# A change to a kernel

A Trainium2 kernel in Tile for eight cores. Each change is traced through the code before it is run; then its result is given, and at the end why.

## The inputs

From the reference program:

~~~python
D_MODEL = 1024
BATCH = 1
SEQ = 256
DEPTH = 1
GRID_W = 64
CTX_LEN = 256
N_MIXERS = 2
N_HEADS = 16
HEAD_DIM = D_MODEL // N_HEADS
NA_MAX_ROWS = 8
NA_COLS = 16
POOL_SIZES = (2, 4, 8, 16)
N_POOL_GROUPS = len(POOL_SIZES)
POOL_GROUP_DIM = D_MODEL // N_POOL_GROUPS
N_EXPERTS = 32
TOP_K = 4
D_EXPERT = D_MODEL
SWIGLU_LIMIT = 7.0
SWIGLU_ALPHA = 1.702
RMS_EPS = 1e-6
N_ATTN_LAYERS = (DEPTH + N_MIXERS - 1) // N_MIXERS
N_POOL_LAYERS = DEPTH // N_MIXERS
kernel_name = 'hybrid_natten_pool_moe_dit'
_drawn_inputs = setup_float32
def setup_float32(seed: int = 0) -> dict:
    key = jax.random.key(0)
    ks = jax.random.split(key, 20)
    f32 = jnp.float32
    D = D_MODEL
    nrm = lambda k, shape, s: jax.random.normal(k, shape, f32) * s
    return {
        'x': nrm(ks[0], (BATCH, SEQ, D), 1.0),
        'c': nrm(ks[1], (BATCH, D), 1.0),
        'ctx': nrm(ks[2], (BATCH, CTX_LEN, D), 1.0),
        'c_ctx': nrm(ks[3], (D,), 1.0),
        'ada_w': nrm(ks[4], (DEPTH, D, 6 * D), 0.5 * D ** -0.5),
        'ada_b': nrm(ks[5], (DEPTH, 6 * D), 0.02),
        'norm_g': 1.0 + nrm(ks[6], (DEPTH, 4, D), 0.05),
        'na_w_qkv': nrm(ks[7], (N_ATTN_LAYERS, D, 3 * D), D ** -0.5),
        'na_w_o': nrm(ks[8], (N_ATTN_LAYERS, D, D), D ** -0.5),
        'na_rpb': nrm(ks[9], (N_ATTN_LAYERS, N_HEADS, 2 * NA_MAX_ROWS - 1, 2 * NA_COLS - 1), 0.1),
        'pool_w': nrm(ks[10], (N_POOL_LAYERS, N_POOL_GROUPS, POOL_GROUP_DIM, POOL_GROUP_DIM), POOL_GROUP_DIM ** -0.5),
        'pool_b': nrm(ks[11], (N_POOL_LAYERS, N_POOL_GROUPS, POOL_GROUP_DIM), 0.02),
        'pool_scale': 1.0 + nrm(ks[12], (N_POOL_LAYERS, D), 0.1),
        'moe_w_router': nrm(ks[13], (DEPTH, D, N_EXPERTS), D ** -0.5),
        'moe_b_router': nrm(ks[14], (DEPTH, N_EXPERTS), 0.01),
        'moe_w_up': nrm(ks[15], (DEPTH, N_EXPERTS, D, 2 * D_EXPERT), D ** -0.5),
        'moe_b_up': nrm(ks[16], (DEPTH, N_EXPERTS, 2 * D_EXPERT), 0.02),
        'moe_w_down': nrm(ks[17], (DEPTH, N_EXPERTS, D_EXPERT, D), D_EXPERT ** -0.5),
        'moe_b_down': nrm(ks[18], (DEPTH, N_EXPERTS, D), 0.02),
    }
def setup_float32(seed=0):
    import zlib
    import numpy as np
    out = dict(_drawn_inputs(seed))
    spreads = {}
    factors = {'na_rpb': 4.332, 'moe_b_up': 8.0, 'moe_b_down': 8.0, 'moe_b_router': 2.778}
    for name, (base, spread) in spreads.items():
        noise = np.random.default_rng([zlib.crc32(name.encode()), seed]).standard_normal(out[name].shape)
        drawn = base * np.exp(spread * noise) if base else spread * noise
        out[name] = __import__('jax').numpy.asarray(drawn.astype(out[name].dtype))
    for name, factor in factors.items():
        out[name] = (out[name] * factor).astype(out[name].dtype)
    return out
def setup_inputs():
    return {k: jnp.asarray(v).astype(jnp.bfloat16) for k, v in setup_float32(0).items()}
~~~

## The kernel

This version passes the check below.

~~~python
import contextlib
import concourse.bass as bass
from concourse import mybir
from concourse.masks import make_identity
BF = mybir.dt.bfloat16
F32 = mybir.dt.float32
I32 = mybir.dt.int32
ALU = mybir.AluOpType
ACT = mybir.ActivationFunctionType
AX = mybir.AxisListType
G8 = [list(range(8))]
EPS = 1e-6
NEG = -30000.0
def input_shard_spec():
    A = ("core_a", "core_b", "hbm")
    return {
        "c": (None, A),
        "c_ctx": (A,),
        "ada_w": (None, A, None),
        "na_w_o": (None, A, None),
        "na_rpb": (None, A, None, None),
        "moe_w_up": (None, A, None, None),
        "moe_b_up": (None, A, None),
        "moe_w_down": (None, A, None, None),
        "moe_b_down": (None, A, None),
    }
def kernel(tc, ins, outs):
    nc = tc.nc
    out = outs[0]
    V, S, P, PE, SP = nc.vector, nc.scalar, nc.gpsimd, nc.tensor, nc.sync
    def dram(ap, off, pat):
        return bass.AP(ap, off, pat)
    big = []
    def load(dst, src):
        i = SP.dma_start(out=dst, in_=src)
        if len(big) >= 3:
            tc.add_manual_dep(
                i.ins,
                big[-3].ins.name,
                mybir.DependencyInfo(mybir.DependencyClass.Sync, mybir.DependencyReason.DATA),
                reason="load pacing",
            )
        big.append(i)
    def exchange(stream, *moves, **how):
        with tc.collective(replica_groups=G8, shared_outs=[m[0] for m in moves], sems=1, stream=stream) as cc:
            (recv,) = cc.sems
            inc = 0
            for o, i, form, pat, sizes in moves:
                inc += cc.remote_dma_broadcast_einops(o, i, remote_sem=recv, sizes=sizes, **{form: pat})
            cc.wait_inc(recv, inc, acquire=[m[0] for m in moves])
    with (
        tc.sbuf_pool(name="cst", bufs=1) as cst,
        tc.sbuf_pool(name="wts", bufs=14) as wts,
        tc.psum_pool(name="ps", bufs=1) as ps,
        contextlib.ExitStack() as st,
    ):
        at = st.enter_context(tc.sbuf_pool(name="at", bufs=1))
        pid = SP.partition_id()
        cc_in = at.tile([128, 2], BF, name="cc_in")
        S.dma_start(out=cc_in[:, 0:1], in_=ins["c"].rearrange("o p -> p o"))
        S.dma_start(out=cc_in[:, 1:2], in_=ins["c_ctx"].rearrange("(p o) -> p o", o=1))
        ada = at.tile([128, 6144], BF, name="ada")
        load(ada[:, 0:2048], ins["ada_w"][0, :, 0:2048])
        rows = at.tile([128, 2, 128], BF, name="rows")
        S.dma_start(out=rows[0:48, 0], in_=ins["ada_b"][0].rearrange("(k p) -> k p", p=128))
        S.dma_start(out=rows[48:80, 0], in_=ins["norm_g"][0].rearrange("g (k p) -> (g k) p", p=128))
        S.dma_start(out=rows[0:64, 1], in_=ins["moe_b_up"][0].rearrange("e (h p) -> (e h) p", p=128))
        xt = at.tile([128, 4, 1024], BF, name="xt")
        load(xt[:, 0:2], ins["x"][0].rearrange("(t p) d -> p t d", p=128))
        load(xt[:, 2:4], ins["ctx"][0].rearrange("(t p) d -> p t d", p=128))
        wqkv = at.tile([128, 8, 3, 128], BF, name="wqkv")
        wq_src = ins["na_w_qkv"][0].rearrange("(k p) (s h) -> p k s h", p=128, s=3)
        for s3 in (1, 0, 2):
            load(wqkv[:, :, s3], wq_src[:, :, s3, bass.ds(pid * 128, 128)])
        rpb = ins["na_rpb"]
        bias = at.tile([128, 2, 6, 64], BF, name="bias")
        for r2 in range(2):
            for h in range(2):
                SP.dma_start(
                    out=bias[64 - 64 * r2 : 128 - 64 * r2, h],
                    in_=dram(rpb, h * 465 + (5 - r2) * 31 - 48, [[1, 64], [31, 6], [1, 64]]),
                )
        wo = at.tile([128, 1024], BF, name="wo")
        load(wo[:], ins["na_w_o"][0])
        load(ada[:, 2048:4096], ins["ada_w"][0, :, 2048:4096])
        load(ada[:, 4096:6144], ins["ada_w"][0, :, 4096:6144])
        x0 = cst.tile([128, 256], BF, name="x0")
        for h in range(2):
            SP.dma_start(
                out=x0[64 * h : 64 * h + 64],
                in_=ins["x"][0, bass.ds(pid * 32, 32), 512 * h : 512 * h + 512].rearrange("t (c f) -> t c f", c=2),
            )
        wr = at.tile([128, 8, 32], BF, name="wr")
        SP.dma_start(out=wr[:], in_=ins["moe_w_router"][0].rearrange("(k p) e -> p k e", p=128))
        br = at.tile([32, 32], BF, name="br")
        SP.dma_start(out=br[:], in_=dram(ins["moe_b_router"], 0, [[0, 32], [1, 32]]))
        bd = cst.tile([4, 1024], BF, name="bd")
        SP.dma_start(out=bd[:], in_=ins["moe_b_down"][0])
        wup = [[None] * 4 for _ in range(4)]
        wdn = [[None] * 2 for _ in range(4)]
        for e in range(4):
            us = ins["moe_w_up"][0, e].rearrange("(k p) (s n) -> p k s n", p=128, s=2)
            dsrc = ins["moe_w_down"][0, e].rearrange("(k p) n -> p k n", p=128)
            for q in range(4):
                t = wts.tile([128, 8, 2, 256], BF, name="w", tag="w")
                for s2 in range(2):
                    load(t[:, :, s2], us[:, :, s2, 256 * q : 256 * q + 256])
                wup[e][q] = t
            for hf in range(2):
                t = wts.tile([128, 8, 512], BF, name="w2", tag="w")
                for s2 in range(2):
                    o = 512 * hf + 256 * s2
                    load(t[:, :, 256 * s2 : 256 * s2 + 256], dsrc[:, :, o : o + 256])
                wdn[e][hf] = t
        identf = cst.tile([128, 128], F32, name="identf")
        make_identity(nc, identf[:])
        ident = cst.tile([128, 128], BF, name="ident")
        V.tensor_copy(ident[:], identf[:])
        flip = at.tile([128, 128], BF, name="flip")
        V.memset(flip[:], 0.0)
        P.affine_select(out=flip[:], in_=flip[:], compare_op=ALU.not_equal, fill=1.0, base=-127, pattern=[[1, 128]], channel_multiplier=1)
        tsel = at.tile([128, 32], F32, name="tsel")
        V.tensor_reduce(out=tsel[:], in_=identf[:].rearrange("p (h t c) -> p t h c", h=2, c=2), axis=AX.XY, op=ALU.add)
        bs = cst.tile([128, 2, 32, 2], F32, name="bs")
        for h in range(2):
            V.tensor_copy(bs[:, h], tsel[:].unsqueeze(2).broadcast_to([128, 32, 2]))
        trep = at.tile([128, 4, 32], F32, name="trep")
        V.tensor_copy(trep[:], tsel[:].unsqueeze(1).broadcast_to([128, 4, 32]))
        bsv = bs[:].rearrange("p h t c -> p (h t c)")
        ustr = cst.tile([128, 128], BF, name="ustr")
        V.memset(ustr[:], 1.0)
        P.affine_select(out=ustr[:], in_=ustr[:], compare_op=ALU.is_gt, fill=0.0, base=0, pattern=[[1, 128]], channel_multiplier=-1)
        ones = cst.tile([128, 128], BF, name="ones")
        V.memset(ones[:], 1.0)
        iota1 = cst.tile([128, 256], BF, name="iota1")
        P.iota(iota1[:], pattern=[[1, 256]], base=1, channel_multiplier=0, allow_small_or_imprecise_dtypes=True)
        mhalf = cst.tile([128, 4], F32, name="mhalf")
        V.memset(mhalf[:], -0.5)
        epst = cst.tile([128, 1], F32, name="epst")
        V.memset(epst[:], EPS)
        kTz = at.tile([128, 2, 512], BF, name="kTz")
        v1 = at.tile([128, 4, 2, 65], BF, name="v1")
        V.memset(v1[:, :, :, 64], 1.0)
        for h in range(2):
            V.memset(kTz[64 - 64 * h : 128 - 64 * h, h], 0.0)
        sgs = [cst.tile([128, 2, 256], BF, name=f"sg{i}") for i in range(2)]
        lis = [cst.tile([128, 2, 256], BF, name=f"li{i}") for i in range(2)]
        for i in range(2):
            V.memset(sgs[i][:], 0.0)
            V.memset(lis[i][:], 0.0)
        def rstd(dst, src):
            V.tensor_scalar(dst, src, 1.0 / 1024, EPS, ALU.mult, ALU.add)
            P.tensor_tensor(dst, dst, mhalf[:, 0 : dst.shape[1]], ALU.pow)
        ce = at.tile([128, 2], F32, name="ce")
        S.activation(ce[:], cc_in[:], ACT.Exp, scale=-1.0)
        V.tensor_scalar(ce[:], ce[:], 1.0, None, ALU.add)
        V.reciprocal(ce[:], ce[:])
        V.tensor_tensor(ce[:], ce[:], cc_in[:], ALU.mult)
        cs = at.tile([128, 2, 2], BF, name="cs")
        V.tensor_copy(cs[:, :, 0], ce[:])
        V.tensor_tensor(cs[:, :, 1], ce[:], cs[:, :, 0], ALU.subtract)
        pm1 = ps.tile([128, 16, 2, 2], F32, name="pm1", tag="b", bufs=2)
        for b in range(16):
            PE.matmul(pm1[:, b].rearrange("p v l -> p (v l)"), lhsT=ada[:, 128 * b : 128 * b + 128], rhs=cs[:].rearrange("p v l -> p (v l)"), start=True, stop=True)
        m1 = at.tile([128, 16, 2], F32, name="m1")
        V.tensor_reduce(out=m1[:], in_=pm1[:], axis=AX.X, op=ALU.add)
        m1g = at.tile([128, 8, 32], F32, name="m1g")
        exchange("m1", (m1g[:], m1[:].rearrange("p b v -> p (b v)"), "repeat", "R p f -> S p R f", {}))
        for r2 in range(2):
            bv = bias[64 * r2 : 64 * r2 + 64].rearrange("p h j n -> p (h j) n")
            P.affine_select(out=bv[:, :, 0:48], in_=bv[:, :, 0:48], compare_op=ALU.is_ge, fill=NEG, base=-55, pattern=[[0, 12], [1, 48]], channel_multiplier=1)
            P.affine_select(out=bv[:, :, 16:64], in_=bv[:, :, 16:64], compare_op=ALU.is_ge, fill=NEG, base=54, pattern=[[0, 12], [-1, 48]], channel_multiplier=-1)
        colp = ps.tile([128, 2, 128], BF, name="colp", tag="b", bufs=2)
        PE.transpose(colp[:, 0, 0:80], rows[0:80, 0], ident[0:80, 0:80])
        PE.transpose(colp[:, 1, 0:64], rows[0:64, 1], ident[0:64, 0:64])
        col = cst.tile([128, 80], F32, name="col")
        V.tensor_copy(col[:], colp[:, 0, 0:80])
        bup = cst.tile([128, 4, 16], F32, name="bup")
        V.tensor_copy(bup[:].rearrange("p e h -> p (e h)"), colp[:, 1, 0:64])
        bl1 = cst.tile([128, 4, 8], F32, name="bl1")
        V.tensor_scalar(bl1[:], bup[:, :, 8:16], 1.0, None, ALU.add)
        ab = col[:, 0:48].rearrange("p (v k) -> p v k", k=8)
        ng = col[:, 48:80].rearrange("p (g k) -> p g k", k=8)
        ga = at.tile([128, 8], F32, name="ga")
        V.scalar_tensor_tensor(out=ga[:], in0=ab[:, 1], scalar=1.0, in1=ng[:, 0], op0=ALU.add, op1=ALU.mult)
        ss = at.tile([128, 4], F32, name="ss")
        rs = at.tile([128, 4], F32, name="rs")
        for t2 in range(2):
            for t in (2 * t2, 2 * t2 + 1):
                sq = at.tile([128, 1024], BF, name="sq", bufs=2)
                if t % 2 == 0:
                    S.activation(sq[:], xt[:, t], ACT.Square, accum_out=ss[:, t : t + 1])
                else:
                    V.scalar_tensor_tensor(out=sq[:], in0=xt[:, t], scalar=1.0, in1=xt[:, t], op0=ALU.mult, op1=ALU.mult, accum_out=ss[:, t : t + 1])
            rstd(rs[:, 2 * t2 : 2 * t2 + 2], ss[:, 2 * t2 : 2 * t2 + 2])
            for t in (2 * t2, 2 * t2 + 1):
                V.tensor_scalar(xt[:, t], xt[:, t], rs[:, t : t + 1], None, ALU.mult)
        pmod = at.tile([128, 16, 2], F32, name="pmod")
        V.tensor_reduce(out=pmod[:].rearrange("p b v -> p (b v)"), in_=m1g[:].rearrange("p r f -> p f r"), axis=AX.X, op=ALU.add)
        Am = at.tile([128, 8, 2], F32, name="Am")
        Bm = at.tile([128, 8, 2], F32, name="Bm")
        V.tensor_tensor(Am[:], pmod[:, 8:16], ng[:, 0].unsqueeze(2).broadcast_to([128, 8, 2]), ALU.mult)
        V.tensor_tensor(Am[:], Am[:], ga[:].unsqueeze(2).broadcast_to([128, 8, 2]), ALU.add)
        V.tensor_tensor(Bm[:], pmod[:, 0:8], ab[:, 0].unsqueeze(2).broadcast_to([128, 8, 2]), ALU.add)
        hT = at.tile([128, 8, 512], BF, name="hT")
        for k in range(8):
            tp = ps.tile([128, 512], BF, name="tp", tag="a", bufs=4)
            for t in range(4):
                PE.transpose(tp[:, 128 * t : 128 * t + 128], xt[:, t, 128 * k : 128 * k + 128], ident[:])
            V.tensor_scalar(hT[:, k, 0:256], tp[:, 0:256], Am[:, k, 0:1], Bm[:, k, 0:1], ALU.mult, ALU.add)
            S.activation(hT[:, k, 256:512], tp[:, 256:512], ACT.Identity, scale=Am[:, k, 1:2], bias=Bm[:, k, 1:2])
        kps = ps.tile([128, 512], F32, name="kps", tag="c", bufs=2)
        qps = ps.tile([128, 256], F32, name="qps", tag="c", bufs=2)
        for k in range(8):
            PE.matmul(kps[:], lhsT=wqkv[:, k, 1], rhs=hT[:, k], start=k == 0, stop=k == 7)
            PE.matmul(qps[:], lhsT=wqkv[:, k, 0], rhs=hT[:, k, 0:256], start=k == 0, stop=k == 7)
        qT = at.tile([128, 256], BF, name="qT")
        S.activation(qT[:], qps[:], ACT.Copy, scale=0.125)
        V.tensor_copy(kTz[0:64, 0], kps[0:64])
        S.copy(kTz[64:128, 1], kps[64:128])
        vps = ps.tile([128, 4, 128], F32, name="vps", tag="b", bufs=2)
        units = [(0, 0), (1, 0), (0, 1), (1, 1)]
        nm = at.tile([128, 4], F32, name="nm")
        pT = at.tile([128, 4, 4, 128], BF, name="pT")
        oT = at.tile([128, 256], BF, name="oT")
        dgs = []
        for u, (h, qt) in enumerate(units):
            sp = ps.tile([128, 512], F32, name="sp", tag="a", bufs=4)
            bflat = bias[:, h, 2 - 2 * qt : 6 - 2 * qt].rearrange("p j n -> p (j n)")
            PE.matmul(sp[:], lhsT=qT[:, 128 * qt : 128 * qt + 128], rhs=kTz[:, h], start=True, stop=False)
            PE.matmul(sp[:, 0:256], lhsT=flip[:], rhs=bflat, start=False, stop=True)
            V.tensor_reduce(out=nm[:, u : u + 1], in_=sp[:], axis=AX.X, op=ALU.max, negate=True)
            dg = at.tile([128, 128], BF, name="dg", bufs=4)
            V.tensor_scalar(dg[:], ident[:], nm[:, u : u + 1], None, ALU.mult)
            dgs.append(dg)
        for t in range(4):
            for k in range(8):
                PE.matmul(vps[:, t], lhsT=hT[:, k, 128 * t : 128 * t + 128], rhs=wqkv[:, k, 2], start=k == 0, stop=k == 7)
        S.copy(v1[:, :, :, 0:64], vps[:].rearrange("p t (h d) -> p t h d", h=2))
        otp = ps.tile([128, 4, 65], F32, name="otp", tag="c", bufs=2)
        otT = ps.tile([128, 256], BF, name="otT", tag="c", bufs=2)
        ri = at.tile([128, 4], F32, name="ri")
        otm = at.tile([128, 2, 2, 64], BF, name="otm")
        for u, (h, qt) in enumerate(units):
            qs = slice(128 * qt, 128 * qt + 128)
            sT = ps.tile([128, 4, 128], F32, name="sT", tag="a", bufs=4)
            bflat = bias[:, h, 2 - 2 * qt : 6 - 2 * qt].rearrange("p j n -> p (j n)")
            for kt in range(4):
                PE.matmul(sT[:, kt], lhsT=kTz[:, h, 128 * kt : 128 * kt + 128], rhs=qT[:, qs], start=True, stop=False)
                if kt < 2:
                    PE.matmul(sT[:, kt], lhsT=bflat[:, 128 * kt : 128 * kt + 128], rhs=flip[:], start=False, stop=False)
                PE.matmul(sT[:, kt], lhsT=ones[:], rhs=dgs[u][:], start=False, stop=True)
            S.activation(pT[:, u], sT[:], ACT.Exp)
            for kt in range(4):
                PE.matmul(otp[:, u], lhsT=pT[:, u, kt], rhs=v1[:, kt, h], start=kt == 0, stop=kt == 3)
            V.reciprocal(ri[:, u : u + 1], otp[:, u, 64:65])
            V.tensor_scalar(otm[:, qt, h], otp[:, u, 0:64], ri[:, u : u + 1], None, ALU.mult)
            if h:
                PE.transpose(otT[:, qs], otm[:, qt].rearrange("p h d -> p (h d)"), ident[:])
                V.tensor_copy(oT[:, qs], otT[:, qs])
        pm2 = ps.tile([128, 32, 2], F32, name="pm2", tag="b", bufs=2)
        for b in range(32):
            PE.matmul(pm2[:, b], lhsT=ada[:, 2048 + 128 * b : 2176 + 128 * b], rhs=cs[:, 0], start=True, stop=True)
        m2 = at.tile([128, 32], F32, name="m2")
        V.tensor_reduce(out=m2[:], in_=pm2[:], axis=AX.X, op=ALU.add)
        m2g = at.tile([128, 8, 32], F32, name="m2g")
        exchange("m2", (m2g[:], m2[:], "repeat", "R p f -> S p R f", {}))
        mxa = at.tile([128, 8, 256], BF, name="mxa")
        oTv = oT[:].rearrange("p (t b) -> p b t", b=2)
        for hf in range(2):
            mxh = at.tile([128, 2, 512], BF, name="mxh", bufs=2)
            for b in range(2):
                mp = ps.tile([128, 512], F32, name="mp", tag="a", bufs=4)
                PE.matmul(mp[:], lhsT=oTv[:, b], rhs=wo[:, 512 * hf : 512 * hf + 512], start=True, stop=True)
                (V.tensor_copy if b else S.copy)(mxh[:, b], mp[:])
            exchange(f"mx{hf}", (mxa[64 * hf : 64 * hf + 64], mxh[:].rearrange("p b d -> p (b d)"), "rearrange", "R (S i) (j f) -> S (i j) R f", dict(i=16, j=4)))
        cv = at.tile([128, 4, 8], F32, name="cv")
        V.tensor_reduce(out=cv[:].rearrange("p v k -> p (v k)"), in_=m2g[:].rearrange("p r f -> p f r"), axis=AX.X, op=ALU.add)
        V.tensor_tensor(cv[:], cv[:], ab[:, 2:6], ALU.add)
        V.tensor_tensor(cv[:, 0], cv[:, 0], ng[:, 1], ALU.mult)
        V.scalar_tensor_tensor(out=cv[:, 2], in0=cv[:, 2], scalar=1.0, in1=ng[:, 2], op0=ALU.add, op1=ALU.mult)
        V.tensor_tensor(cv[:, 3], cv[:, 3], ng[:, 3], ALU.mult)
        ch = at.tile([128, 2, 4, 8], BF, name="ch")
        V.tensor_copy(ch[:, 0], cv[:])
        V.tensor_tensor(ch[:, 1], cv[:], ch[:, 0], ALU.subtract)
        lt = at.tile([128, 8, 2, 2, 32, 2], BF, name="lt")
        for h in range(2):
            for c2 in range(2):
                src = ch[:].rearrange("p l v (h c j) -> p (l v) h c j", h=2, c=2)[:, :, h, c2]
                (P if c2 else V).tensor_copy(lt[:, :, :, h, :, c2], src.unsqueeze(3).broadcast_to([128, 8, 2, 32]))
        md = cst.tile([128, 4, 256], F32, name="md")
        for v2 in range(2):
            mdp = ps.tile([128, 2, 2, 128], F32, name="mdp", tag="c", bufs=2)
            for v in range(2):
                for j in range(2):
                    for l in range(2):
                        PE.matmul(mdp[:, v, j], lhsT=lt[:, 4 * l + 2 * v2 + v, j].rearrange("p h t c -> p (h t c)"), rhs=ident[:], start=l == 0, stop=l == 1)
            S.copy(md[:, 2 * v2 : 2 * v2 + 2].rearrange("p v f -> p (v f)"), mdp[:].rearrange("p v j f -> p (v j f)"))
        clp = ps.tile([32, 32], F32, name="clp", tag="b", bufs=2)
        for k in range(8):
            for l in range(2):
                PE.matmul(clp[:], lhsT=ch[:, l, 1, k : k + 1].broadcast_to([128, 32]), rhs=wr[:, k], start=k == 0 and l == 0, stop=k == 7 and l == 1)
        cl = at.tile([32, 32], F32, name="cl")
        V.tensor_tensor(cl[:], clp[:], br[:], ALU.add)
        def slot_sum(src):
            o = ps.tile([128, 256], F32, name="slots", tag="b", bufs=2)
            for r in range(8):
                PE.matmul(o[:], lhsT=ident[:], rhs=src[:, r], start=r == 0, stop=r == 7)
            return o
        mxs = slot_sum(mxa)
        s1 = at.tile([128, 1], F32, name="s1")
        sqj = at.tile([128, 256], BF, name="sqj")
        S.activation(sqj[:], mxs[:], ACT.Square, accum_out=s1[:])
        p1 = ps.tile([128, 1], F32, name="p1", tag="c", bufs=2)
        PE.matmul(p1[:], lhsT=bsv, rhs=s1[:], start=True, stop=True)
        r1 = at.tile([128, 1], F32, name="r1")
        rstd(r1[:], p1[:])
        x1 = cst.tile([128, 256], F32, name="x1")
        V.scalar_tensor_tensor(out=x1[:], in0=mxs[:], scalar=r1[:], in1=md[:, 0], op0=ALU.mult, op1=ALU.mult)
        V.tensor_tensor(x1[:], x1[:], x0[:], ALU.add)
        s2 = at.tile([128, 1], F32, name="s2")
        S.activation(sqj[:], x1[:], ACT.Square, accum_out=s2[:])
        y = at.tile([128, 256], F32, name="y")
        V.tensor_tensor(y[:], x1[:], md[:, 2], ALU.mult)
        p2 = ps.tile([128, 2], F32, name="p2", tag="c", bufs=2)
        PE.matmul(p2[:, 0:1], lhsT=bsv, rhs=s2[:], start=True, stop=True)
        PE.matmul(p2[:, 1:2], lhsT=trep[:].rearrange("p a t -> p (a t)"), rhs=s2[:], start=True, stop=True)
        r2 = at.tile([128, 2], F32, name="r2")
        rstd(r2[:], p2[:])
        tp2 = ps.tile([128, 2, 128], F32, name="tp2", tag="a", bufs=4)
        for j in range(2):
            PE.transpose(tp2[:, j], y[:, 128 * j : 128 * j + 128], identf[:])
        yt = at.tile([128, 2, 2, 128], BF, name="yt")
        S.copy(yt[:, 0], tp2[:])
        V.tensor_tensor(yt[:, 1], tp2[:], yt[:, 0], ALU.subtract)
        lg = ps.tile([32, 32], F32, name="lg", tag="b", bufs=2)
        for l in range(2):
            for j in range(2):
                yv = yt[:, l, j].rearrange("p (h t c) -> p h c t", h=2, c=2)
                for h in range(2):
                    for c2 in range(2):
                        f, z = (l, j, h, c2) == (0, 0, 0, 0), (l, j, h, c2) == (1, 1, 1, 1)
                        PE.matmul(lg[:], lhsT=yv[:, h, c2], rhs=wr[:, 4 * h + 2 * c2 + j], start=f, stop=z)
        snd = cst.tile([128, 256], BF, name="snd")
        V.scalar_tensor_tensor(out=snd[:], in0=y[:], scalar=r2[:, 0:1], in1=md[:, 1], op0=ALU.mult, op1=ALU.add)
        ls = at.tile([32, 32], F32, name="ls")
        V.scalar_tensor_tensor(out=ls[:], in0=lg[:], scalar=r2[0:32, 1:2], in1=cl[:], op0=ALU.mult, op1=ALU.add)
        t8 = at.tile([32, 8], F32, name="t8")
        V.max(out=t8[:], in_=ls[:])
        nmx = at.tile([32, 1], F32, name="nmx")
        V.tensor_scalar(nmx[:], t8[:, 0:1], -1.0, None, ALU.mult)
        ex = at.tile([32, 32], F32, name="ex")
        S.activation(ex[:], ls[:], ACT.Exp, bias=nmx[:])
        eg = at.tile([32, 32], F32, name="eg")
        es = at.tile([32, 1], F32, name="es")
        V.scalar_tensor_tensor(out=eg[:], in0=ls[:], scalar=t8[:, 3:4], in1=ex[:], op0=ALU.is_ge, op1=ALU.mult, accum_out=es[:])
        V.reciprocal(es[:], es[:])
        gx = cst.tile([32, 32], F32, name="gx")
        V.tensor_scalar(gx[:], eg[:], es[:], None, ALU.mult)
        warm = cst.tile([32, 1], F32, name="warm")
        S.activation(warm[:], gx[:, 0:1], ACT.Silu)
        st.close()
        wk = st.enter_context(tc.sbuf_pool(name="ex", bufs=1, reuse_waits="tile"))
        GX = wk.tile([128, 2, 4, 256], BF, name="GX")
        exchange("hx", *[(GX[:, hf], snd[64 * hf : 64 * hf + 64], "repeat", "R (i j) f -> S (R i) j f", dict(i=16, j=4)) for hf in range(2)])
        gsel = wk.tile([128, 2, 4], F32, name="gsel")
        exchange("gx", (gsel[:], gx[:], "rearrange", "R (i b) (S e) -> S (R i) b e", dict(i=16, S=8)))
        gbf = wk.tile([128, 2, 4], BF, name="gbf")
        V.tensor_copy(gbf[:], gsel[:])
        msk = wk.tile([128, 2, 4], BF, name="msk")
        V.tensor_scalar(msk[:], gsel[:], 0.0, None, ALU.is_gt)
        pp = ps.tile([128, 2, 4], F32, name="pp", tag="b", bufs=2)
        PE.matmul(pp[:].rearrange("p b e -> p (b e)"), lhsT=ustr[:], rhs=msk[:].rearrange("p b e -> p (b e)"), start=True, stop=False)
        PE.matmul(pp[:, 1], lhsT=ones[:], rhs=msk[:, 0], start=False, stop=True)
        tot = ps.tile([1, 4], F32, name="tot", tag="b", bufs=2)
        for b in range(2):
            PE.matmul(tot[:], lhsT=ones[:, 0:1], rhs=msk[:, b], start=b == 0, stop=b == 1)
        cnt = wk.tile([1, 8], I32, name="cnt")
        V.tensor_scalar(cnt[:, 0:4], tot[:], 1.0, None, ALU.max)
        cf = wk.tile([1, 4], F32, name="cf")
        V.tensor_scalar(cf[:], tot[:], 128.0, 255.0, ALU.is_gt, ALU.mult)
        V.tensor_scalar(cnt[:, 4:8], cf[:], 1.0, None, ALU.add)
        _, vals = nc.values_load_multi_w_load_instructions(
            cnt[:],
            engines=[PE.engine, V.engine, S.engine],
            skip_runtime_bounds_check_because="a count of 256 tokens, at least 1 by the max; the wide extents are 1 or 256",
        )
        nE, wE = vals[0:4], vals[4:8]
        PE.move_shape([PE.shape_register(i) for i in range(4)], [[(1, v)] for v in nE])
        PE.move_shape([PE.shape_register(4 + i) for i in range(4)], [[(1, v)] for v in wE])
        for eng in (V, S):
            eng.move_shape([eng.shape_register(i) for i in range(4)], [[(1, v), (256, 2)] for v in nE])
            eng.move_shape([eng.shape_register(4 + i) for i in range(4)], [[(1, v)] for v in nE])
        V.move_shape([V.shape_register(8 + i) for i in range(4)], [[(1, v)] for v in wE])
        def dyn(eng, i, ap):
            return ap.shape_from_register(eng.shape_register(i))
        posm = wk.tile([128, 2, 4], F32, name="posm")
        V.scalar_tensor_tensor(out=posm[:], in0=pp[:], scalar=1.0, in1=msk[:], op0=ALU.add, op1=ALU.mult)
        gs = wk.tile([128, 2, 4], F32, name="gs")
        XT = wk.tile([128, 4, 8, 256], BF, name="XT")
        GT = wk.tile([128, 4, 2, 2, 128], BF, name="GT")
        gT4 = wk.tile([4, 2, 128], BF, name="gT4")
        ysb = wk.tile([128, 4, 2, 1024], BF, name="ysb")
        def gather(e):
            oh = wk.tile([128, 2, 256], BF, name="oh", bufs=2)
            for b in range(2):
                V.tensor_scalar(oh[:, b], iota1[:], posm[:, b, e : e + 1], None, ALU.is_equal)
            for k2 in range(4):
                gp = ps.tile([128, 2, 256], F32, name="gp", tag="b", bufs=2)
                for k in range(2):
                    for b in range(2):
                        kk = 2 * k2 + k
                        lh = GX[:, kk // 4, 2 * b + (kk // 2) % 2, (kk % 2) * 128 : (kk % 2) * 128 + 128]
                        PE.matmul(dyn(PE, e, gp[:, k]), lhsT=lh, rhs=dyn(PE, e, oh[:, b]), start=b == 0, stop=b == 1)
                dst = XT[:, e, 2 * k2 : 2 * k2 + 2]
                if k2 % 2:
                    V.tensor_copy(dyn(V, e, dst), dyn(V, e, gp[:]))
                else:
                    S.activation(dyn(S, e, dst), dyn(S, e, gp[:]), ACT.Copy)
        def scatter_weights(e):
            ohg = wk.tile([128, 2, 256], BF, name="ohg", bufs=2)
            if e == 0:
                V.tensor_scalar(gs[:], gsel[:], 1.0 / 1.702, None, ALU.mult)
            for b in range(2):
                V.tensor_scalar(ohg[:, b], iota1[:], posm[:, b, e : e + 1], gs[:, b, e : e + 1], ALU.is_equal, ALU.mult)
            tg = ps.tile([128, 2, 2, 128], BF, name="tpg", tag="b", bufs=2)
            for s2 in range(2):
                for b in range(2):
                    PE.transpose(tg[:, s2, b], ohg[:, b, 128 * s2 : 128 * s2 + 128], ident[:])
            S.copy(GT[:, e], tg[:])
            V.memset(ysb[:, e, 1], 0.0)
            if e == 0:
                tg4 = ps.tile([4, 2, 128], BF, name="tpg4", tag="b", bufs=2)
                for b in range(2):
                    PE.transpose(tg4[:, b], gbf[:, b], ident[:])
                V.tensor_copy(gT4[:], tg4[:])
        accs = [wk.tile([128, 2, 512], BF, name=f"acc{i}") for i in range(2)]
        fxa = wk.tile([128, 8, 256], BF, name="fxa")
        part = wk.tile([128, 2, 1024], BF, name="part")
        gather(0)
        for e in range(4):
            act = wk.tile([128, 8, 256], BF, name="act", bufs=2)
            if e == 3:
                for b in range(2):
                    for hf in range(2):
                        cp = ps.tile([128, 512], F32, name="cp0", tag="c", bufs=2)
                        sl = slice(512 * hf, 512 * hf + 512)
                        PE.matmul(cp[:], lhsT=gT4[:, b], rhs=bd[:, sl], start=True, stop=False)
                        for e2 in range(3):
                            for s2 in range(2):
                                o = 512 * hf + 256 * s2
                                PE.matmul(dyn(PE, 4 + e2, cp[:, 256 * s2 : 256 * s2 + 256]), lhsT=GT[:, e2, 1, b], rhs=dyn(PE, 4 + e2, ysb[:, e2, 1, o : o + 256]), start=False, stop=False)
                            PE.matmul(cp[:], lhsT=GT[:, e2, 0, b], rhs=ysb[:, e2, 0, sl], start=False, stop=e2 == 2)
                        (S.copy if hf else V.tensor_copy)(part[:, b, sl], cp[:])
            for q in range(4):
                ug = ps.tile([128, 2, 256], F32, name="ug", tag="a", bufs=4)
                ul = ps.tile([128, 2, 256], F32, name="ul", tag="a", bufs=4)
                for s2, u in enumerate((ug, ul)):
                    for j in range(2):
                        for k in range(8):
                            PE.matmul(dyn(PE, e, u[:, j]), lhsT=wup[e][q][:, k, s2, 128 * j : 128 * j + 128], rhs=dyn(PE, e, XT[:, e, k]), start=k == 0, stop=k == 7)
                gl = wk.tile([128, 2, 256], F32, name="gl", bufs=2)
                sg, li = sgs[q % 2], lis[q % 2]
                for j in range(2):
                    f = 2 * q + j
                    V.tensor_scalar(dyn(V, 4 + e, gl[:, j]), dyn(V, 4 + e, ug[:, j]), bup[:, e, f : f + 1], 7.0, ALU.add, ALU.min)
                S.activation(dyn(S, e, sg[:]), dyn(S, e, gl[:]), ACT.Silu, scale=1.702)
                for j in range(2):
                    f = 2 * q + j
                    S.activation(dyn(S, 4 + e, li[:, j]), dyn(S, 4 + e, ul[:, j]), ACT.Identity, bias=bl1[:, e, f : f + 1])
                V.tensor_scalar(dyn(V, e, li[:]), dyn(V, e, li[:]), 8.0, -6.0, ALU.min, ALU.max)
                V.tensor_tensor(act[:, 2 * q : 2 * q + 2], li[:], sg[:], ALU.mult)
            if e < 3:
                gather(e + 1)
            else:
                warm2 = wk.tile([32, 1], F32, name="warm2")
                S.activation(warm2[:], act[0:32, 7, 0:1], ACT.Sqrt, scale=0.0, bias=epst[0:32])
            scatter_weights(e)
            for hf in range(2):
                acc = accs[hf]
                for s2 in range(2):
                    ws = slice(256 * s2, 256 * s2 + 256)
                    sl = slice(512 * hf + 256 * s2, 512 * hf + 256 * s2 + 256)
                    y = ps.tile([128, 2, 256], F32, name="y", tag="c", bufs=2)
                    for k in range(8):
                        PE.matmul(dyn(PE, 4 + e, y[:, 1]), lhsT=act[:, k, 128:256], rhs=dyn(PE, 4 + e, wdn[e][hf][:, k, ws]), start=k == 0, stop=k == 7)
                    for k in range(8):
                        PE.matmul(y[:, 0], lhsT=act[:, k, 0:128], rhs=wdn[e][hf][:, k, ws], start=k == 0, stop=k == 7)
                    V.tensor_copy(dyn(V, 8 + e, ysb[:, e, 1, sl]), dyn(V, 8 + e, y[:, 1]))
                    S.copy(ysb[:, e, 0, sl], y[:, 0])
                    if e == 3:
                        for b in range(2):
                            cp = ps.tile([128, 256], F32, name="cp", tag="a", bufs=4)
                            PE.matmul(cp[:], lhsT=ident[:], rhs=part[:, b, sl], start=True, stop=False)
                            PE.matmul(dyn(PE, 7, cp[:]), lhsT=GT[:, 3, 1, b], rhs=dyn(PE, 7, ysb[:, 3, 1, sl]), start=False, stop=False)
                            PE.matmul(cp[:], lhsT=GT[:, 3, 0, b], rhs=ysb[:, 3, 0, sl], start=False, stop=True)
                            (S.copy if b else V.tensor_copy)(acc[:, b, ws], cp[:])
                if e == 3:
                    exchange(f"fx{hf}", (fxa[64 * hf : 64 * hf + 64], acc[:].rearrange("p b d -> p (b d)"), "rearrange", "R (S i) (j f) -> S (i j) R f", dict(i=16, j=4)))
        fxs = slot_sum(fxa)
        s3 = wk.tile([128, 1], F32, name="s3")
        sq3 = wk.tile([128, 256], BF, name="sq3")
        S.activation(sq3[:], fxs[:], ACT.Square, accum_out=s3[:])
        p3 = ps.tile([128, 1], F32, name="p3", tag="c", bufs=2)
        PE.matmul(p3[:], lhsT=bsv, rhs=s3[:], start=True, stop=True)
        r3 = wk.tile([128, 1], F32, name="r3")
        S.activation(r3[:], p3[:], ACT.Sqrt, scale=1.0 / 1024, bias=epst[:])
        V.reciprocal(r3[:], r3[:])
        o1 = wk.tile([128, 256], F32, name="o1")
        V.scalar_tensor_tensor(out=o1[:], in0=fxs[:], scalar=r3[:], in1=md[:, 3], op0=ALU.mult, op1=ALU.mult)
        ob = wk.tile([128, 256], BF, name="ob")
        V.tensor_tensor(ob[:], o1[:], x1[:], ALU.add)
        OX = wk.tile([128, 2, 4, 256], BF, name="OX")
        for hf in range(2):
            exchange(f"ox{hf}", (OX[:, hf], ob[64 * hf : 64 * hf + 64], "repeat", "R (i j) f -> S (R i) j f", dict(i=16, j=4)))
        for hf in range(2):
            (SP, S)[hf].dma_start(
                out=out[0, :, 512 * hf : 512 * hf + 512].rearrange("(p b) d -> p b d", b=2),
                in_=OX[:, hf].rearrange("p (b c) f -> p b (c f)", b=2),
            )
~~~

## The check

Each version is built for the chip and then run in the instruction-level simulator with its race detector on. The run must end, and the outputs must be finite and agree with the reference within bounds. A version can fail by a data race, a semaphore race, a deadlock, NaN or inf, wrong values, a read of memory that it has not written, or a refusal by the build. The simulator fills memory that was never written with NaN and refuses most reads of bytes that still belong to an earlier tile. Tile gives a tile its slot at its first write; tiles of one tag take their slots in the order in which the code first writes them, while other ready work may be reordered; a deadlock over slots is found when the kernel is built. The race detector takes semaphore waits and drains, with what follows from them, as order. Queue order serves between TensorE's matmuls and transposes, except in the row-tile case below; on another engine it does not order a compute instruction's write after an earlier compute instruction's read, whatever the distance. It also counts as data races, when nothing orders them, two engines on one PSUM bank and 32-partition quadrant, reads included; two matmuls from different row tiles of one tiling mode into one bank and quadrant; and two Pool instructions in which different Q7 cores both read or both write the same 16 partitions, the cores being counted from each operand's start partition. A wait on an engine's compute instruction covers its earlier compute instructions. Most reads of SBUF or PSUM bytes last written under another tensor's name are refused, padding included.

## Change 1, to the kernel above

~~~diff
--- before.py
+++ after.py
@@ -50,24 +50,28 @@
             cc.wait_inc(recv, inc, acquire=[m[0] for m in moves])
     with (
         tc.sbuf_pool(name="cst", bufs=1) as cst,
-        tc.sbuf_pool(name="wts", bufs=14) as wts,
+        tc.sbuf_pool(name="wts", bufs=13) as wts,
         tc.psum_pool(name="ps", bufs=1) as ps,
         contextlib.ExitStack() as st,
     ):
         at = st.enter_context(tc.sbuf_pool(name="at", bufs=1))
-        pid = SP.partition_id()
+        GX = cst.tile([128, 2, 4, 256], BF, name="GX")
+        gsel = cst.tile([128, 2, 4], F32, name="gsel")
+        fxa = cst.tile([128, 8, 256], BF, name="fxa")
+        OX = cst.tile([128, 2, 4, 256], BF, name="OX")
         cc_in = at.tile([128, 2], BF, name="cc_in")
-        S.dma_start(out=cc_in[:, 0:1], in_=ins["c"].rearrange("o p -> p o"))
+        SP.dma_start(out=cc_in[:, 0:1], in_=ins["c"].rearrange("o p -> p o"))
         S.dma_start(out=cc_in[:, 1:2], in_=ins["c_ctx"].rearrange("(p o) -> p o", o=1))
         ada = at.tile([128, 6144], BF, name="ada")
         load(ada[:, 0:2048], ins["ada_w"][0, :, 0:2048])
-        rows = at.tile([128, 2, 128], BF, name="rows")
-        S.dma_start(out=rows[0:48, 0], in_=ins["ada_b"][0].rearrange("(k p) -> k p", p=128))
-        S.dma_start(out=rows[48:80, 0], in_=ins["norm_g"][0].rearrange("g (k p) -> (g k) p", p=128))
-        S.dma_start(out=rows[0:64, 1], in_=ins["moe_b_up"][0].rearrange("e (h p) -> (e h) p", p=128))
         xt = at.tile([128, 4, 1024], BF, name="xt")
         load(xt[:, 0:2], ins["x"][0].rearrange("(t p) d -> p t d", p=128))
         load(xt[:, 2:4], ins["ctx"][0].rearrange("(t p) d -> p t d", p=128))
+        rows = at.tile([128, 2, 128], BF, name="rows")
+        SP.dma_start(out=rows[0:48, 0], in_=ins["ada_b"][0].rearrange("(k p) -> k p", p=128))
+        SP.dma_start(out=rows[48:80, 0], in_=ins["norm_g"][0].rearrange("g (k p) -> (g k) p", p=128))
+        SP.dma_start(out=rows[0:64, 1], in_=ins["moe_b_up"][0].rearrange("e (h p) -> (e h) p", p=128))
+        pid = SP.partition_id()
         wqkv = at.tile([128, 8, 3, 128], BF, name="wqkv")
         wq_src = ins["na_w_qkv"][0].rearrange("(k p) (s h) -> p k s h", p=128, s=3)
         for s3 in (1, 0, 2):
@@ -208,7 +212,10 @@
             for t in range(4):
                 PE.transpose(tp[:, 128 * t : 128 * t + 128], xt[:, t, 128 * k : 128 * k + 128], ident[:])
             V.tensor_scalar(hT[:, k, 0:256], tp[:, 0:256], Am[:, k, 0:1], Bm[:, k, 0:1], ALU.mult, ALU.add)
-            S.activation(hT[:, k, 256:512], tp[:, 256:512], ACT.Identity, scale=Am[:, k, 1:2], bias=Bm[:, k, 1:2])
+            if k in (3, 6):
+                V.tensor_scalar(hT[:, k, 256:512], tp[:, 256:512], Am[:, k, 1:2], Bm[:, k, 1:2], ALU.mult, ALU.add)
+            else:
+                S.activation(hT[:, k, 256:512], tp[:, 256:512], ACT.Identity, scale=Am[:, k, 1:2], bias=Bm[:, k, 1:2])
         kps = ps.tile([128, 512], F32, name="kps", tag="c", bufs=2)
         qps = ps.tile([128, 256], F32, name="qps", tag="c", bufs=2)
         for k in range(8):
@@ -288,26 +295,27 @@
             for c2 in range(2):
                 src = ch[:].rearrange("p l v (h c j) -> p (l v) h c j", h=2, c=2)[:, :, h, c2]
                 (P if c2 else V).tensor_copy(lt[:, :, :, h, :, c2], src.unsqueeze(3).broadcast_to([128, 8, 2, 32]))
+        clp = ps.tile([32, 32], F32, name="clp", tag="b", bufs=2)
+        for k in range(8):
+            for l in range(2):
+                PE.matmul(clp[:], lhsT=ch[:, l, 1, k : k + 1].broadcast_to([128, 32]), rhs=wr[:, k], start=k == 0 and l == 0, stop=k == 7 and l == 1)
+        cl = at.tile([32, 32], F32, name="cl")
+        V.tensor_tensor(cl[:], clp[:], br[:], ALU.add)
         md = cst.tile([128, 4, 256], F32, name="md")
         for v2 in range(2):
             mdp = ps.tile([128, 2, 2, 128], F32, name="mdp", tag="c", bufs=2)
             for v in range(2):
                 for j in range(2):
                     for l in range(2):
-                        PE.matmul(mdp[:, v, j], lhsT=lt[:, 4 * l + 2 * v2 + v, j].rearrange("p h t c -> p (h t c)"), rhs=ident[:], start=l == 0, stop=l == 1)
+                        last_md = PE.matmul(mdp[:, v, j], lhsT=lt[:, 4 * l + 2 * v2 + v, j].rearrange("p h t c -> p (h t c)"), rhs=ident[:], start=l == 0, stop=l == 1)
             S.copy(md[:, 2 * v2 : 2 * v2 + 2].rearrange("p v f -> p (v f)"), mdp[:].rearrange("p v j f -> p (v j f)"))
-        clp = ps.tile([32, 32], F32, name="clp", tag="b", bufs=2)
-        for k in range(8):
-            for l in range(2):
-                PE.matmul(clp[:], lhsT=ch[:, l, 1, k : k + 1].broadcast_to([128, 32]), rhs=wr[:, k], start=k == 0 and l == 0, stop=k == 7 and l == 1)
-        cl = at.tile([32, 32], F32, name="cl")
-        V.tensor_tensor(cl[:], clp[:], br[:], ALU.add)
         def slot_sum(src):
             o = ps.tile([128, 256], F32, name="slots", tag="b", bufs=2)
             for r in range(8):
                 PE.matmul(o[:], lhsT=ident[:], rhs=src[:, r], start=r == 0, stop=r == 7)
             return o
-        mxs = slot_sum(mxa)
+        with tc.issue_after(last_md.ins):
+            mxs = slot_sum(mxa)
         s1 = at.tile([128, 1], F32, name="s1")
         sqj = at.tile([128, 256], BF, name="sqj")
         S.activation(sqj[:], mxs[:], ACT.Square, accum_out=s1[:])
@@ -361,9 +369,7 @@
         S.activation(warm[:], gx[:, 0:1], ACT.Silu)
         st.close()
         wk = st.enter_context(tc.sbuf_pool(name="ex", bufs=1, reuse_waits="tile"))
-        GX = wk.tile([128, 2, 4, 256], BF, name="GX")
         exchange("hx", *[(GX[:, hf], snd[64 * hf : 64 * hf + 64], "repeat", "R (i j) f -> S (R i) j f", dict(i=16, j=4)) for hf in range(2)])
-        gsel = wk.tile([128, 2, 4], F32, name="gsel")
         exchange("gx", (gsel[:], gx[:], "rearrange", "R (i b) (S e) -> S (R i) b e", dict(i=16, S=8)))
         gbf = wk.tile([128, 2, 4], BF, name="gbf")
         V.tensor_copy(gbf[:], gsel[:])
@@ -435,7 +441,6 @@
                     PE.transpose(tg4[:, b], gbf[:, b], ident[:])
                 V.tensor_copy(gT4[:], tg4[:])
         accs = [wk.tile([128, 2, 512], BF, name=f"acc{i}") for i in range(2)]
-        fxa = wk.tile([128, 8, 256], BF, name="fxa")
         part = wk.tile([128, 2, 1024], BF, name="part")
         gather(0)
         for e in range(4):
@@ -452,24 +457,31 @@
                                 PE.matmul(dyn(PE, 4 + e2, cp[:, 256 * s2 : 256 * s2 + 256]), lhsT=GT[:, e2, 1, b], rhs=dyn(PE, 4 + e2, ysb[:, e2, 1, o : o + 256]), start=False, stop=False)
                             PE.matmul(cp[:], lhsT=GT[:, e2, 0, b], rhs=ysb[:, e2, 0, sl], start=False, stop=e2 == 2)
                         (S.copy if hf else V.tensor_copy)(part[:, b, sl], cp[:])
-            for q in range(4):
+            def up(q):
                 ug = ps.tile([128, 2, 256], F32, name="ug", tag="a", bufs=4)
                 ul = ps.tile([128, 2, 256], F32, name="ul", tag="a", bufs=4)
-                for s2, u in enumerate((ug, ul)):
+                for s2, u in enumerate((ul, ug)):
                     for j in range(2):
                         for k in range(8):
-                            PE.matmul(dyn(PE, e, u[:, j]), lhsT=wup[e][q][:, k, s2, 128 * j : 128 * j + 128], rhs=dyn(PE, e, XT[:, e, k]), start=k == 0, stop=k == 7)
+                            PE.matmul(dyn(PE, e, u[:, j]), lhsT=wup[e][q][:, k, 1 - s2, 128 * j : 128 * j + 128], rhs=dyn(PE, e, XT[:, e, k]), start=k == 0, stop=k == 7)
                 gl = wk.tile([128, 2, 256], F32, name="gl", bufs=2)
                 sg, li = sgs[q % 2], lis[q % 2]
                 for j in range(2):
                     f = 2 * q + j
+                    S.activation(dyn(S, 4 + e, li[:, j]), dyn(S, 4 + e, ul[:, j]), ACT.Identity, bias=bl1[:, e, f : f + 1])
+                for j in range(2):
+                    f = 2 * q + j
                     V.tensor_scalar(dyn(V, 4 + e, gl[:, j]), dyn(V, 4 + e, ug[:, j]), bup[:, e, f : f + 1], 7.0, ALU.add, ALU.min)
                 S.activation(dyn(S, e, sg[:]), dyn(S, e, gl[:]), ACT.Silu, scale=1.702)
-                for j in range(2):
-                    f = 2 * q + j
-                    S.activation(dyn(S, 4 + e, li[:, j]), dyn(S, 4 + e, ul[:, j]), ACT.Identity, bias=bl1[:, e, f : f + 1])
+            def gate(q):
+                sg, li = sgs[q % 2], lis[q % 2]
                 V.tensor_scalar(dyn(V, e, li[:]), dyn(V, e, li[:]), 8.0, -6.0, ALU.min, ALU.max)
                 V.tensor_tensor(act[:, 2 * q : 2 * q + 2], li[:], sg[:], ALU.mult)
+            for q in range(4):
+                up(q)
+                if q:
+                    gate(q - 1)
+            gate(3)
             if e < 3:
                 gather(e + 1)
             else:
@@ -483,9 +495,9 @@
                     sl = slice(512 * hf + 256 * s2, 512 * hf + 256 * s2 + 256)
                     y = ps.tile([128, 2, 256], F32, name="y", tag="c", bufs=2)
                     for k in range(8):
+                        PE.matmul(y[:, 0], lhsT=act[:, k, 0:128], rhs=wdn[e][hf][:, k, ws], start=k == 0, stop=k == 7)
+                    for k in range(8):
                         PE.matmul(dyn(PE, 4 + e, y[:, 1]), lhsT=act[:, k, 128:256], rhs=dyn(PE, 4 + e, wdn[e][hf][:, k, ws]), start=k == 0, stop=k == 7)
-                    for k in range(8):
-                        PE.matmul(y[:, 0], lhsT=act[:, k, 0:128], rhs=wdn[e][hf][:, k, ws], start=k == 0, stop=k == 7)
                     V.tensor_copy(dyn(V, 8 + e, ysb[:, e, 1, sl]), dyn(V, 8 + e, y[:, 1]))
                     S.copy(ysb[:, e, 0, sl], y[:, 0])
                     if e == 3:
@@ -510,7 +522,6 @@
         V.scalar_tensor_tensor(out=o1[:], in0=fxs[:], scalar=r3[:], in1=md[:, 3], op0=ALU.mult, op1=ALU.mult)
         ob = wk.tile([128, 256], BF, name="ob")
         V.tensor_tensor(ob[:], o1[:], x1[:], ALU.add)
-        OX = wk.tile([128, 2, 4, 256], BF, name="OX")
         for hf in range(2):
             exchange(f"ox{hf}", (OX[:, hf], ob[64 * hf : 64 * hf + 64], "repeat", "R (i j) f -> S (R i) j f", dict(i=16, j=4)))
         for hf in range(2):
~~~

### Trace

1. Hunks in diff order.
- `wts` goes from 14 to 13 slots of tag "w". `GX`, `gsel`, `fxa`, `OX` become `cst` tiles.
- The `c` and `rows` DMAs go to the SP queue, with `rows` after `xt`. `pid` is read later.
- The context half of `hT` for k = 3 and 6 moves from ScalarE to VectorE.
- `clp`/`cl` (tag "b") move ahead of `md` (tag "c"). `slot_sum(mxa)` sits under `tc.issue_after(last_md.ins)`.
- The `wk` definitions of the four tiles go.
- The expert loop is split into `up(q)` and `gate(q)`: `ul` is multiplied before `ug`, and the gating is delayed by one trip.
- In the down projection `y[:, 0]` comes before `y[:, 1]`.

2. Does SBUF still fit while `at` is open? Bytes per partition, padded to 32.
- wts: 13 × 8192 = 106496.
- cst, old: x0 512, bd 2048, identf 512, ident 256, bs 512, ustr 256, ones 256, iota1 512, mhalf and epst 64, sgs 2048, lis 2048, col 320, bup 256, bl1 128, md 4096, x1 1024, snd 512, gx 128, warm 32, which is 15520. New: 3 × 4096 + 32 = 12320. Sum 27840.
- at: ada 12288, xt 8192, hT 8192, wqkv 6144; sq, pT, mxa, mxh, lt at 4096 each; wo and kTz at 2048 each; bias 1536, v1 1056; m1g, m2g, dg, y, yt at 1024 each; rows, wr, trep, qT, oT, otm, sqj at 512 each; small tiles about 2200. About 72900.
- Total about 207200 against 208 KiB = 212992. It fits with about 5.7 KB spare. With 14 slots it would not have.
- In the `ex` phase `wk` loses 12320 and the weights 8192, so it shrinks.

3. Can 13 slots deadlock? Expert e owns tiles 6e to 6e+5, and tile n waits for the release of n−13. Tile 13 (`wup[2][1]`) waits for tile 0, read only by `up(0)` of e = 0. Tile 18 (`wup[3][0]`) waits for tile 5 (`wdn[0][1]`). Tile 23 waits for tile 10 (`wdn[1][0]`). Every awaited reader belongs to expert 0 or 1, and its own weights are tiles 0 to 11, which all fit at once. The pacing edge goes from a load to the third one before it, which is backwards too. There is no cycle, only a later prefetch. The engine that issues the remote DMAs is not printed; the loads that wait for slots already waited on expert 0 at 14 slots, and now begin one tile sooner.

4. Who writes the four moved tiles before their first read? `GX` is written by "hx" over both halves, 128 partitions in all; `gsel` by "gx"; `fxa` by "fx0" and "fx1" at partitions 0–63 and 64–127; `OX` by "ox0" and "ox1". Each exchange ends in `cc.wait_inc(recv, inc, acquire=...)` before the readers. In `cst` the bytes belong to no earlier tile, so an early remote write harms nothing, and every core computes the same address. The bodies of `tc.collective` are not printed.

5. Startup DMAs. `pid` is first used in the `wqkv` loads, below its new line. The two `cc_in` DMAs fill separate columns, as before. `rows` is read only at 0:80 and 0:64 of its two halves, which the three DMAs fill. Closed.

6. Is the VectorE form legal for k = 3 and 6? It has one PSUM tensor input, `tp[:, 256:512]`, and two F32 pointer scalars of shape [128,1]; the Trainium skill on the VectorE scalar operands requires both to share a dtype, and they do. The output is bf16 in SBUF. Both instructions on that bank now run on one engine. The arithmetic, x·A + B, is the same as Identity with scale and bias.

7. Tag "b" order remains pm2, clp, slots, lg; "c" remains mdp, mdp, p1. `last_md` is bound to the last matmul of v2 = 1. `issue_after` adds edges to it from the eight TensorE matmuls of `slot_sum`. Does `last_md` depend on slots or mxs? It reads `lt` and `ident`, and `lt` comes from `ch`, `cv`, `m2g`. The mdp slots need otp and otT done, and the second one needs nothing after mxs. No cycle.

8. Are the weight halves right after the swap? `enumerate((ul, ug))` gives s2 = 0 to `ul` with index `1 - s2` = 1, and s2 = 1 to `ug` with index 0. Earlier `ug` had 0 and `ul` had 1. Same pairing.

9. The delayed gate. Parities: up(0) writes sg0/li0; up(1) writes sg1/li1; gate(0) reads 0; up(2) rewrites 0; gate(1) reads 1; up(3) rewrites 1; gate(2) reads 0; gate(3) reads 1. The next expert's up(0) follows gate(2) and gate(3). No pair is overwritten before its gate in program order, and Tile turns each read-then-write into a wait. `up` is called within the same trip, so `e` and `act` are current. `warm2` and the down matmuls follow gate(3), so all eight rows of `act` are written.

10. PSUM "a": up(0) takes two banks, up(1) two; up(2)'s `ul` waits for the `li` activations of up(0), which wait for no later gate: li0 was last read in the preceding expert's gate(2). `gl` with 2 buffers frees on Silu. No circular wait.

11. Does the first_mm of `y[:, 1]` damage `y[:, 0]`? One y tile is one 2 KiB bank. The Trainium skill on PSUM says first_mm clears bits over the bank and not data. All eight matmuls of `y[:, 0]` precede the start on `y[:, 1]`, so no open sum is lost. VectorE reads `y[:, 1]` at extent wE, the matmul's own; ScalarE reads `y[:, 0]` in full. Tile serializes the two reads of the bank.

12. Weighing. Space, slots, parities, weight pairing and bank bits all close. The riskiest new access is up(2)'s write of `li` and `sg` after the delayed gate, closed by `if q: gate(q - 1)` running before the next `up`. Next are the remote writes into the early `cst` tiles, closed by the acquire in `exchange`. The forecast is that the version passes.

Verdict before the run: it passes the check (chance of passing: 88 in 100).

### Result

The version passed the check.

## Why change 1 passed

A near version was refused by the build:

~~~text
ValueError: Not enough space for pool "at" with 71.1875 kb per partition, max_allocated=0 in MemoryType.SB. There was 68.65625 kb per partition left
Pool allocated at kernel.py:70
~~~

From that version to this one:

~~~diff
--- before.py
+++ after.py
@@ -51,5 +51,5 @@
     with (
         tc.sbuf_pool(name="cst", bufs=1) as cst,
-        tc.sbuf_pool(name="wts", bufs=14) as wts,
+        tc.sbuf_pool(name="wts", bufs=13) as wts,
         tc.psum_pool(name="ps", bufs=1) as ps,
         contextlib.ExitStack() as st,
~~~

The tightest place is space while `at` is open. The change adds `GX`, `fxa` and `OX` (4096 bytes each) and `gsel` (32) to `cst`, which stays allocated under `at`: 12320 bytes, or 12.03125 KiB, per partition. The line that keeps it right is `tc.sbuf_pool(name="wts", bufs=13)`. A slot is 8 × 2 × 256 × 2 = 8192 bytes.

The near version differs only in `bufs=14`. Its message gives the rule and the numbers: "at" needs 71.1875 KiB and 68.65625 KiB were left, 2.53125 KiB short. One slot fewer leaves 76.65625 KiB, so "at" fits with 5.46875 KiB (5600 bytes) over. With 14 slots and those four tiles still in `wk`, 80.6875 KiB would have been left, which is why the kernel before the change fits.

Thirteen slots also raise no slot cycle: tile n waits for tile n−13, so tiles 13 to 23 wait for 0 to 10, all of experts 0 and 1, whose tiles 0 to 11 fit together.

The other risk is the delayed gate. `if q:` / `gate(q - 1)` reads `sgs`/`lis` of one parity before the next `up` rewrites that parity, and Tile orders the accesses.

On a chip. No chip run of this version is shown, and a pass in the simulator leaves that open.

The trace in hindsight. Step 2 decided it: it added the pools in bytes and said "With 14 slots it would not have", which the message confirms. Its `at` sum of about 72900 matches 71.1875 KiB, or 72896. Its "about 5.7 KB spare" is false: the message leaves 5600 bytes at 13 slots, because 114688 + 27840 + 70304 is 212832, 160 below the assumed 212992; the printed lines do not explain those 160.

Steps 7 to 11 recount correctly, and so does step 3 except its last sentence: at 14 slots only tiles 14 to 19 waited on expert 0, while tiles 20 to 23 waited for tiles 6 to 9, which belong to expert 1. No cycle follows from that either. The pass settles the slot waits of step 3 for the build. Step 4 rests on `tc.collective`, whose body is not printed, and on a guess that "every core computes the same address"; the pass supports both in the simulator only.

To carry over. When tiles move from a late pool into one that stays open under a large early pool, add up the early phase in bytes per partition, and where a slot is given up to pay for it, check which tile each later load then waits for.
